# A change to a kernel

A Trainium2 kernel in raw Bass. Each change is traced through the code before it is run; then its result is given, and at the end why.

## The inputs

From the reference program:

~~~python
D_MODEL = 1024
BATCH = 1
SEQ = 1024
DEPTH = 2
N_HEADS_A = 8
HEAD_DIM = 64
WIDTH_A = N_HEADS_A * HEAD_DIM
N_IDX_HEADS = 8
IDX_DIM = 32
TOPK_MAX = 256
Q_BLOCK = 128
IDX_SCALE = (N_IDX_HEADS ** -0.5) * (IDX_DIM ** -0.5)
N_GROUPS_B = 8
GROUP_DIM_B = 64
WIDTH_B = N_GROUPS_B * GROUP_DIM_B
CHUNK = 128
IN_SPLITS = (WIDTH_A, HEAD_DIM, HEAD_DIM, N_IDX_HEADS * IDX_DIM, IDX_DIM, N_IDX_HEADS, WIDTH_B, WIDTH_B)
IN_WIDTH = WIDTH_A + 2 * HEAD_DIM + N_IDX_HEADS * IDX_DIM + IDX_DIM + N_IDX_HEADS + 2 * WIDTH_B
CONV_WIDTH = 31
D_FF = 4 * D_MODEL
ROPE_THETA = 10000.0
EPS = 1e-6
N_EVEN = (DEPTH + 1) // 2
N_ODD = DEPTH // 2
kernel_name = "hybrid_dsa_gmlp_conformer_block"
_drawn_inputs = setup_inputs
def setup_inputs(seed: int = 0) -> dict:
    key = jax.random.key(seed)
    ks = jax.random.split(key, 24)
    f32 = jnp.float32
    nrm = lambda k, shape, scale: jax.random.normal(k, shape, f32) * scale
    gain = lambda k, shape: 1.0 + 0.05 * jax.random.normal(k, shape, f32)
    x = jax.random.normal(ks[0], (BATCH, SEQ, D_MODEL), f32)
    offs = jax.random.randint(ks[1], (BATCH, 1), 0, 1024, dtype=jnp.int32)
    positions = (offs + jnp.arange(SEQ, dtype=jnp.int32)[None, :]).astype(jnp.int32)
    return {
        "x": x,
        "positions": positions,
        "ev_g_norm": gain(ks[2], (N_EVEN, D_MODEL)),
        "ev_w_in": nrm(ks[3], (N_EVEN, D_MODEL, IN_WIDTH), D_MODEL ** -0.5),
        "ev_g_q": gain(ks[4], (N_EVEN, HEAD_DIM)),
        "ev_g_k": gain(ks[5], (N_EVEN, HEAD_DIM)),
        "ev_g_kidx": gain(ks[6], (N_EVEN, IDX_DIM)),
        "ev_g_vb": gain(ks[7], (N_EVEN, WIDTH_B)),
        "ev_w_s": nrm(ks[8], (N_EVEN, N_GROUPS_B, CHUNK, CHUNK), 0.5 * CHUNK ** -0.5),
        "ev_b_s": 1.0 + nrm(ks[9], (N_EVEN, N_GROUPS_B, CHUNK), 0.05),
        "ev_w_out": nrm(ks[10], (N_EVEN, WIDTH_A + WIDTH_B, D_MODEL), (WIDTH_A + WIDTH_B) ** -0.5),
        "od_g_norm": gain(ks[11], (N_ODD, D_MODEL)),
        "od_w_pw1": nrm(ks[12], (N_ODD, D_MODEL, 2 * D_MODEL), D_MODEL ** -0.5),
        "od_w_dw": nrm(ks[13], (N_ODD, CONV_WIDTH, D_MODEL), CONV_WIDTH ** -0.5),
        "od_b_dw": nrm(ks[14], (N_ODD, D_MODEL), 0.01),
        "od_g_conv": gain(ks[15], (N_ODD, D_MODEL)),
        "od_w_pw2": nrm(ks[16], (N_ODD, D_MODEL, D_MODEL), D_MODEL ** -0.5),
        "ff_g_norm": gain(ks[17], (DEPTH, D_MODEL)),
        "ff_w1": nrm(ks[18], (DEPTH, D_MODEL, D_FF), D_MODEL ** -0.5),
        "ff_w2": nrm(ks[19], (DEPTH, D_FF, D_MODEL), 0.5 * D_FF ** -0.5),
    }
def setup_inputs(seed=0):
    import zlib
    import numpy as np
    out = dict(_drawn_inputs(seed))
    spreads = {}
    factors = {'ev_g_q': 8.0,
     'ev_g_k': 8.0,
     'ev_g_kidx': 5.064,
     'ev_g_vb': 7.143,
     'od_b_dw': 6.855,
     'ev_b_s': 4.107,
     'od_g_norm': 3.249,
     'od_g_conv': 3.043}
    for name, (base, spread) in spreads.items():
        noise = np.random.default_rng([zlib.crc32(name.encode()), seed]).standard_normal(out[name].shape)
        drawn = base * np.exp(spread * noise) if base else spread * noise
        out[name] = __import__('jax').numpy.asarray(drawn.astype(out[name].dtype))
    for name, factor in factors.items():
        out[name] = (out[name] * factor).astype(out[name].dtype)
    return out
~~~

## The kernel

This version passes the check below. Parts that the changes do not touch are left out, as marked.

~~~python
from contextlib import ExitStack
import numpy as np
import concourse.bass as bass
from concourse import mybir
ALU = mybir.AluOpType
ACT = mybir.ActivationFunctionType
F32 = mybir.dt.float32
F32R = mybir.dt.float32r
I32 = mybir.dt.int32
BF16 = mybir.dt.bfloat16
AX_X = mybir.AxisListType.X
P = 128
# ... lines 13 to 15 left out
HALF = 512
# ... lines 17 to 40 left out
STAGES = [("wout", 0, WOUT, 8), ("ff0", 0, FF0, 64), ("wout", 1, WOUT, 8), ("pw1", 0, PW1, 16),
          ("ff0", 1, FF0, 64), ("pw1", 1, PW1, 16),
# ... lines 43 to 47 left out
    _n += _count
NUNIT = _n
AHEAD = 3
NORM_AT, Q_AT = (3, 2), 6
CAT_AT = ((2, 5), (1, 4))
LAST_CAT_AT = 7
def cats_at(half, a):
    t, h = a // 8, a % 8
    found = [(t - 1, g) for g in range(2) if h == CAT_AT[half][g] and t % 4]
    if h == LAST_CAT_AT and t % 4 == 3:
        found.append((t, 0))
    return found
IN_FLIGHT = (4, 2)
KEYS_TURN = {(5, 3): 0, (6, 1): 1, (6, 7): 2, (7, 6): 3, (19, 1): 4, (20, 1): 5, (21, 1): 6, (22, 1): 7}
QI_TURN = {(7, 2): 2, (8, 6): 3, (20, 7): 4, (24, 0): 5}
LOGIT_PLAN = {8: 4, 9: 4, 10: 4, 11: 4, **{at: 3 for at in range(21, 31)}, 31: 2}
LATE = 6
QI_LATE = {25: 6, 27: 7}
TOPK_PLAN = {11: 1, 12: 1, 13: 1, 14: 1, 15: 1, 18: 1, 24: 1, 25: 1}
TOPK_BESIDE = (12, 13, 14, 15, 20, 21, 22, 23)
LEFT_OUT = P // 8
assert sum(TOPK_PLAN.values()) + len(TOPK_BESIDE) == LEFT_OUT
TOPK_ALONE = (26, 26, 27, 27, 28, 29, 30)
TOPK_BEHIND = [4 * LEFT_OUT + 2 * n for n in range(len(TOPK_ALONE), ROUNDS - LEFT_OUT)]
TOPK_HEADS = [n in (12, 14, 15, 16, 17, 18, 20, 21, 22) for n in range(64)]
assert sum(TOPK_HEADS) == len(TOPK_BEHIND)
STEPS_01 = 2 * (LEFT_OUT + ROUNDS)
KEY_TILES = (4, 5, 6, 7)
BY_SIGN = (6, 7)
KEY_BITS = 31
# ... lines 78 to 85 stand in the diff
X_SQUARES = {9: (0, 1), 10: (2, 3, 4), 11: (5, 6, 7)}
SPATIAL_AT = {(14, -1): 0, (15, -1): 1, (16, -1): 2, (19, -1): 3, (26, 0): 4, (27, 2): 5, (28, 2): 6, (29, -1): 7}
Q_FIRST = (29, -1)
SLOTS_AT = {(29, 2): 0, (29, 5): 1, (30, 0): 2, (30, 3): 3, (30, 6): 4, (31, 0): 5, (31, 3): 6, (31, 6): 7}
QI_ROTATE = {4: 2, 6: 3, 19: 4, 20: 5, 27: 6, 28: 7}
Q_ROTATE = {8: 0, 11: 1, 29: 2, 31: 3}
LOGIT_TILES = [(t, h, c0, min(c0 + HALF, P * (t + 1))) for t in range(2, 8) for h in range(IH)
               for c0 in range(0, P * (t + 1), HALF)]
def chunk_of(s):
    return ORDER[s // 16][s // 4 % 4]
def processed(s):
    return {3: 4, 4: 3}.get(s, s)
def step_of(c, t):
    return 16 * (t // 4) + 4 * ORDER[t // 4].index(c) + t % 4
def turned_at(half, a):
    if a in (32, 33, 34) and half:
        return 32 if a == 32 else None
    b = a - 2 if half else a - 1 if a <= HEADS else a - 3
    first = 32 * half if half or a <= HEADS else HEADS
    return b if first <= b < 32 * half + 32 else None
def summed_at(half, a):
    if a in (34, 35) and half:
        return 32 if a == 34 else None
    b = a - 3 if half else a - 2 if a <= HEADS + 1 else a - 4
    first = 32 * half if half or a <= HEADS + 1 else HEADS
    return b if first <= b < 32 * half + 32 else None
def slots_of(half):
    return range(32 * half, 32 * half + 36 - half)
def units_behind(s):
    return {0: (s + 4, s + 5), 1: (s + 5,), 2: (s + 5,), 3: ()}[s % 4] if 4 <= s < NSTEP - 4 else ()
# ... lines 116 to 126 left out
def transposition_groups():
    groups = []
    for s in range(NSTEP):
        for _, _, kind, t in events(s):
            if kind in ("k", "qi"):
                groups += [(kind, t, g) for g in range(1 + (kind == "qi"))]
    for half in range(2):
# ... lines 134 to 146 left out
    return {key: n for n, key in enumerate(groups)}
# ... lines 148 to 152 left out
UPS = {("ff0", 0): 0, ("ff0", 1): 32, ("ff1", 0): 64, ("ff1", 1): 64 + 8 * SOLO}
# ... lines 154 to 174 left out
def loads_of(m):
    return [n for n, load in enumerate(W_LOADS) if load[0] == m]
# ... lines 177 to 187 left out
CONV_IN = {("ff0", 1): "conv0", ("ff1", 0): "conv1"}
# ... lines 189 to 202 left out
    bank = BANK_OF_TILE[half][CONV_ORDER[half][n][1]]
# ... lines 204 to 228 left out
def build(nc, x_t, positions, inv_freq, weights, gains, g_head, g_vb, w_s, b_s, w_dw, out_t):
    with ExitStack() as ctx:
        base = (nc.sbuf_base + 31) // 32 * 32
        def put(name, at, shape, dt=F32):
            size = int(np.prod(shape[1:])) * 4
            return nc.alloc_sbuf_tensor_at(name, shape, dt, offset=base + at), at + size
        KB = 1024
        h_buf, _ = put("h_buf", 0, [P, 2, KT, HALF], F32R)
        hid_buf, _ = put("hid_buf", 32 * KB, [P, 2, KT, HALF], F32R)
        first_p, _ = put("first_p", 32 * KB, [P, 2, KT, HALF])
        w_buf, _ = put("w_buf", 64 * KB, [P, 2, KT, HALF], F32R)
        raw, _ = put("raw", 96 * KB, [P, 2, KT, P])
        xt0, _ = put("xt0", 104 * KB, [P, KT, HALF])
        xt1, _ = put("xt1", 120 * KB, [P, KT, HALF])
# ... lines 243 to 249 left out
        pos_i, _ = put("pos_i", at_pos, [P, 8], I32)
# ... lines 251 to 253 left out
        for half in range(2):
# ... lines 255 to 261 left out
        q_tok, _ = put("q_tok", 120 * KB, [P, 8, HEADS, HD])
        x_in, _ = put("x_in", 120 * KB, [P, KT, HALF])
# ... lines 264 to 279 left out
        early, _ = put("early", a, [P, 2, KT, P])
        qi_t6, _ = put("qi_t6", a, [P, IH, P], F32R)
        qi_t7, _ = put("qi_t7", 120 * KB, [P, IH, P], F32R)
        late_tmp, _ = put("late_tmp", 124 * KB, [P, 2, HALF])
# ... lines 284 to 292 left out
        gain, a = put("gain", a, [P, 6, KT])
        gh, at_half = put("gh", a, [P, HD + 2 * KH])
        minus_half, end_half = put("minus_half", at_half, [P, HEADS])
        wdw, a = put("wdw", a, [P, KT, CONV])
        assert end_half <= a
        small, a = put("small", a, [P, 176])
        at_sums = a
        sq_ring, a = put("sq_ring", a, [P, 2, HALF])
        sq_sum, a = put("sq_sum", a, [P, HALF])
        again = a
        qi_t0, a = put("qi_t0", again, [P, IH, P], F32R)
        qi_t1, _ = put("qi_t1", at_sums, [P, IH, P], F32R)
        qi_t = [None, None, qi_t0, qi_t1, qi_t0, qi_t1, qi_t6, qi_t7]
        qi_stack, a = put("qi_stack", a, [P, IH, 3, ID], F32R)
        ws, a = put("ws", a, [P, GROUPS, P])
        rope_tables, a = put("rope_tables", a, [P, 2, 8, KH])
        sin, cos = rope_tables[:, 0], rope_tables[:, 1]
        ki_t, a = put("ki_t", a, [P, SEQ], F32R)
        late_rope, _ = put("late_rope", a, [P, HALF])
        gvb, a = put("gvb", a, [P, HALF])
        end_z = a
        a_tok0, _ = put("a_tok0", again, [P, HALF])
        rms_bc, a = put("rms_bc", again, [P, HALF])
        tri_up, _ = put("tri_up", a, [P, P])
        diag_buf, a = put("diag_buf", a, [P, HALF])
        at_t_ring = a
        t_ring, a = put("t_ring", a, [P, 2, HALF])
        mask2, _ = put("mask2", a, [P, 3 * P])
        s_ring, a = put("s_ring", a, [P, 2, HALF])
        conv_bc, a = put("conv_bc", a, [P, HALF])
# ... lines 323 to 329 stand in the diff
        b_f32, _ = put("b_f32", 0, [P, 2, KT, HALF])
        pair_hid, _ = put("pair_hid", 32 * KB, [P, 2, KT, HALF])
        h_second, _ = put("h_second", 136 * KB, [P, KT, HALF])
        h_first, at = put("h_first", 136 * KB + KT * (CONV - 1 + HALF) * 4, [P, KT, HALF])
        b_kept, at = put("b_kept", at, [P, 4, HALF])
        w_more, at = put("w_more", at_t_ring, [P, 2, 2, 4, P])
        w_sum, _ = put("w_sum", at, [P, 2, 2, 4, P])
        w_kept, _ = put("w_kept", at_sums, [P, 2, 2, 4, P])
        q_t1 = nc.alloc_sbuf_tensor_at("q_t1", [P, HEADS, P], F32R, offset=base + at_t_ring)
        q_t = [q_t0, q_t1]
        assert max(a + 2 * KB, end_z) + base <= nc.sbuf_usable_end, (a, end_z)
        x_kept = nc.dram_tensor("x_kept", (P, KT, HALF), F32)
        diag = diag_buf[:]
        def yflat(k, at):
            return y_buf[:, k, bass.ds(at, HALF)]
        def scaled_tap(n):
            return (tap_early if n < sum(PW1_POOL) else u_ring)[:, n % 2]
# ... lines 347 to 358 stand in the diff
        top8 = [small[:, 28:36], small[:, 36:44]]
        row_sum = [small[:, 44:52], small[:, 52:60]]
        neg_max = small[:, 60:64]
        r_inv = small[:, 64:72]
        vsum = small[:, 72:74]
        st_k = small[:, 74:78].rearrange("p (a b) -> p a b", a=2)
        r_k = pool_var[:, 4:8].rearrange("p (a b) -> p a b", a=2)
        r_v = pool_var[:, 8:10]
        w_idx = [small[:, 80 + 8 * n:88 + 8 * n] for n in range(4)]
        r_q = small[:, 112:176].rearrange("p (t h) -> p t h", t=8)
        w_tile = [raw[:, n].rearrange("p (a k) n -> p a k n", a=2) for n in range(2)] + [w_more[:, n] for n in range(2)]
        x_slot = [[x_in[:, k] for k in range(KT)],
                  [x_in[:, 4 + k] for k in range(4)] + [b_tok[:, k, :] for k in range(4, KT)]]
        def sem(name):
            return ctx.enter_context(nc.semaphore(name))
        consts_in = sem("consts_in")
        rope_in = sem("rope_in")
        far_up = sem("far_up")
        early_in = [sem("early_in0"), sem("early_in1")]
        consts_up = sem("consts_up")
        rope_up = sem("rope_up")
        rope_arg = sem("rope_arg")
        x_in_full = [sem(f"x_in_full{n}") for n in range(KT)]
        gains_in = sem("gains_in")
        ws_up = sem("ws_up")
        qi_done = sem("qi_done")
        q_done = sem("q_done")
        landed = [sem("landed0"), sem("landed1")]
        hi_up = sem("hi_up")
        first_lo = sem("first_lo")
# ... lines 389 to 428 left out
        key_signed = sem("key_signed")
        key_next = sem("key_next")
        key_counted = sem("key_counted")
# ... lines 432 to 462 left out
        dve_chain = sem("dve_chain")
# ... lines 464 to 467 left out
        PREP = {name: n for n, name in enumerate(PREPS)}
        STATS = ["z0", "z1", "ff0_0", "pw1_0", "ff0_1", "conv0", "pw1_1", "ff1_0", "conv1", "ff1_1"]
        STAT = {name: n for n, name in enumerate(STATS)}
        BCS = [s for s in STATS if s[0] != "z"]
        BC = {name: n for n, name in enumerate(BCS)}
        OPERAND = {("ff0", 0): (h_buf, hid_buf), ("pw1", 0): (h_buf, None), ("ff0", 1): (hid_buf, h_buf),
# ... lines 474 to 489 left out
        def logits_of(a, n):
            if a < 32:
                return psum[:, logit_banks(a), 0:n]
            return psum[:, logit_banks(a):logit_banks(a) + 2, :].rearrange("p b n -> p (b n)")[:, 0:n]
# ... lines 494 to 504 left out
        def relu_of(n):
            if n < LOGITS[4]:
                return psum[:, logit_bank(n), :]
# ... lines 508 to 517 left out
        def product_bank(g):
            return psum[:, g % 4 + (4 if term_of(g) in (A12, S1, S4) else 0), :]
# ... lines 520 to 549 left out
        def _(sp):
# ... lines 551 to 629 left out
            for n, (m, block_index, late) in enumerate(W_LOADS):
# ... lines 631 to 651 left out
        def _(pe):
# ... lines 653 to 656 left out
            def sums_by_token(sums, bank=7):
                for j in range(HT):
                    mm = nc.tensor.matmul(psum[:, bank, j:j + 1], sums[:, j * P:(j + 1) * P], ones[:, 0:1],
                                          start=True, stop=True)
                mm.then_inc(stat_up, 1)
            def broadcast_rms():
                mm = nc.tensor.matmul(psum[:, 7, :], ones[:], diag, start=True, stop=True)
                mm.then_inc(stat_bc, 1)
            def transpose_group(key, parts):
# ... lines 666 to 671 left out
                for dst, src in parts(psum[:, 4 + n % 3, :]):
# ... lines 673 to 675 left out
            nc.tensor.matmul(psum[:, 6, 0:P], ones[:], tri[:], start=True, stop=True).then_inc(far_up, 1)
            def project(s):
# ... lines 678 to 692 left out
                acc = psum[:, bank_of(s), 0:n]
# ... lines 694 to 715 left out
            def index_logits(n):
# ... lines 717 to 723 left out
                nc.tensor.matmul(psum[:, logit_bank(n), 0:c1 - c0], qi_t[t][0:3 * ID, h, :], ki_t[0:3 * ID, c0:c1],
                                 start=True, stop=True).then_inc(logit_up, 1)
            def spatial(t):
# ... lines 727 to 731 left out
                for g in range(GROUPS):
                    mm = nc.tensor.matmul(psum[:, 7, g * GD:(g + 1) * GD], ws[:, g, :], qz[:, g * GD:(g + 1) * GD],
# ... lines 734 to 763 left out
            def scores(a):
# ... lines 765 to 782 left out
                for c0 in range(0, P * (t + 1), HALF):
                    c1 = max(min(c0 + HALF, P * (t + 1)), c0 + 2 * P)
                    dst = psum[:, logit_banks(a) + c0 // HALF, 0:c1 - c0]
# ... lines 786 to 799 left out
            def values(a):
# ... lines 801 to 806 left out
                for b in range(t + 1):
                    mm = nc.tensor.matmul(psum[:, 7, h * HD:(h + 1) * HD], slot(pt_buf, a, P * (t + 1))[:, b * P:(b + 1) * P],
# ... lines 809 to 826 left out
            def gated_half(m, slot):
                pe.wait_ge(lo_up, 32 + m + 1)
                cols = slice(slot * P, (slot + 1) * P)
                for k in range(4, KT):
                    products(psum[:, slot, :], w_buf[:, 0, k, cols], w_buf[:, 1, k, cols],
# ... lines 832 to 843 left out
            def unit(m, slot, operand, ready=None, ready_at=0, logits=()):
# ... lines 845 to 847 left out
                for k in range(KT):
# ... lines 849 to 851 left out
                    mm = products(psum[:, slot, :], w_buf[:, 0, k, cols], w_buf[:, 1, k, cols],
# ... lines 853 to 857 left out
            def attended_half(m, slot, logits=()):
                cols = slice(slot * P, (slot + 1) * P)
                for k in range(4):
                    mm = products(psum[:, slot, :], w_buf[:, 0, k, cols], w_buf[:, 1, k, cols],
# ... lines 862 to 892 left out
            def mlp(stage, half, operand, hidden):
# ... lines 894 to 896 left out
                for q in chunks_of(stage):
# ... lines 898 to 903 left out
                    if q == 3 and (stage, half) == ("ff0", 0):
# ... lines 905 to 913 left out
                    elif q == 3 and (stage, half) == ("ff0", 1):
                        after = conv_rms_jobs(0)
                    units(down, 8, hidden, hid_lo, CREDIT + ups + 8 * q, after)
            for name, half, _, count in STAGES:
# ... lines 918 to 930 left out
                elif name in ("ff0", "ff1"):
# ... lines 932 to 959 left out
        def _(pool):
# ... lines 961 to 973 left out
            def split_lo(w, src, dst_hi, dst_lo, done=lo_up):
                pool.wait_ge(hi_up, w + 1)
                nc.gpsimd.tensor_tensor(dst_lo, src, dst_hi.bitcast(F32), ALU.subtract).then_inc(done, 1)
            chain = [3]
            def link(ins):
                chain[0] += 1
                ins.then_inc(pool_chain, 1)
                pool.wait_ge(pool_chain, chain[0])
# ... lines 982 to 985 left out
            def rope(x, t, heads, d):
# ... lines 987 to 995 left out
                T(x[:, :, 0:h], x[:, :, 0:h], other[:, :, 0:h], ALU.subtract)
                link(T(x[:, :, h:d], x[:, :, h:d], other[:, :, h:d], ALU.add))
            def index_queries(s, t):
# ... lines 999 to 1007 left out
                T(qi_stack[:, :, 1, :], q, qi_stack[:, :, 0, :].bitcast(F32), ALU.subtract).then_inc(qi_done, 1)
# ... lines 1009 to 1094 left out
            def mlp(stage, half, hidden):
                first, ups = FIRST[stage, half], UPS[stage, half]
                for q in chunks_of(stage):
                    def hidden_lo(i, r):
# ... lines 1099 to 1101 left out
                        nc.gpsimd.tensor_tensor(flat(hidden, 1, k), s_ring[:, r % 2],
                                                flat(hidden, 0, k).bitcast(F32), ALU.subtract).then_inc(hid_lo, 1)
# ... lines 1104 to 1113 left out
            def swish_lo(half, dst):
                def job(i, r):
# ... lines 1116 to 1118 left out
                    nc.gpsimd.tensor_tensor(flat(dst, 1, k), v_ring[:, r % 2], flat(dst, 0, k).bitcast(F32),
                                            ALU.subtract).then_inc(act_lo, 1)
                return job
            for name, half, _, count in STAGES:
                first = FIRST[name, half]
                if name in ("ff0", "ff1"):
# ... lines 1125 to 1156 left out
        def _(act):
            chain = [0]
            def link(ins):
                chain[0] += 1
                ins.then_inc(act_chain, 1)
                act.wait_ge(act_chain, chain[0])
# ... lines 1163 to 1192 left out
            def evacuate(s):
                half, c, j = s // 16, chunk_of(s), s % 4
                t = 4 * half + j
                src, r = psum[:, bank_of(s), 0:CHUNK_COLS[c]], r_tok[:, t:t + 1]
# ... lines 1197 to 1199 left out
                if c == KV:
# ... lines 1201 to 1206 left out
                    keys = src[:, K0:QI0].rearrange("p (a d) -> p a d", a=2)
                    for n, (at, d) in enumerate(((0, HD // 2), (HD // 2, ID // 2))):
                        nc.scalar.activation(junk[:, n * HD:n * HD + 2 * d].rearrange("p (a d) -> p a d", a=2),
                                             keys[:, :, at:at + d], ACT.Square, scale=r,
                                             accum_out=st_k[:, t % 2, n:n + 1])
# ... lines 1212 to 1223 left out
                else:
# ... lines 1225 to 1228 left out
                    nc.scalar.activation(src, qz[:], ACT.Square, accum_out=vsum[:, t % 2:t % 2 + 1]
                                         ).then_inc(z_read, 1)
            def keys_out(t):
                act.wait_ge(tr_up, TR["k", t, 0] + 1)
                bank, cols = psum[:, 4 + TR["k", t, 0] % 3, :], slice(t * P, (t + 1) * P)
# ... lines 1234 to 1236 left out
            def index_queries_out(t):
                for g in range(2):
# ... lines 1239 to 1246 left out
                    nc.scalar.copy(qi_t[t][0:3 * ID, 4 * g:4 * g + 4, :].rearrange("p h n -> p (h n)"),
                                   psum[0:3 * ID, 4 + n % 3, :]).then_inc(tr_read, 1)
            def relu(n):
# ... lines 1250 to 1257 left out
                nc.scalar.activation(relu_of(n)[:, 0:c1 - c0], psum[:, logit_bank(n), 0:c1 - c0], ACT.Relu
# ... lines 1259 to 1267 left out
            def bank_out(key, dst, rows=slice(0, P), cols=HALF):
                n = TR[key]
                act.wait_ge(tr_up, n + 1)
                return nc.scalar.copy(dst, psum[rows, 4 + n % 3, 0:cols])
            def cat(t, g):
                j, n = t % 4, TR["cat", t, g]
                act.wait_ge(tr_up, n + 1)
                nc.scalar.copy(hid_buf[:, 0, branch_rows(g), j * P:(j + 1) * P],
                               psum[:, 4 + n % 3, :].rearrange("p (k n) -> p k n", k=4)).then_inc(cat_hi, 1)
                act.wait_ge(cat_hi, 2 * t + g + 1)
                act.sem_inc(tr_read, 1)
            def queries(t):
                for g in range(2):
# ... lines 1281 to 1283 left out
                    nc.scalar.copy(dst, psum[:, 4 + n % 3, :].rearrange("p (h n) -> p h n", h=4)).then_inc(tr_read, 1)
            def attention_slot(a, half=0):
                slots = IN_FLIGHT[half]
                t, h = a // 8, a % 8
                if a < 32 * half + 32:
# ... lines 1289 to 1302 left out
                    nc.scalar.activation(slot(p_buf, a, n), logits, ACT.Exp, bias=bias_of(a), scale=-1.0,
                                         accum_out=row_sum[t % 2][:, h:h + 1]).then_inc(exp_up, 1)
# ... lines 1305 to 1410 left out
                def job(i, r):
                    for j in jobs:
                        if j:
                            j(i, r)
                return job
            def conv_squares(half):
                def job(i, r):
                    k = 4 * i + r
                    act.wait_ge(conv_step, CONV * KT)
                    act.wait_ge(conv_sum, CREDIT + k - 1)
                    nc.scalar.activation(v_ring[:, r % 2], flat(c_buf, None, k), ACT.Square).then_inc(conv_sq, 1)
                def late_job(i, r):
                    done = sum(SQUARED_AT[1][:4 * i + r])
                    for n in range(done, done + SQUARED_AT[1][4 * i + r]):
                        ct = SQUARED[1][n]
                        if ct in ON_POOL:
                            act.wait_ge(conv_pool, POOL_TAPS.index((ON_POOL[ct] - 1, ct)) + 1)
                        else:
                            act.wait_ge(conv_step, taps_before(1) + CONV_ORDER[1].index((CONV - 1, ct)) + 1)
                        act.wait_ge(conv_sum, CREDIT + 8 + n - 1)
                        nc.scalar.activation(v_ring[:, n % 2], flat(c_buf, None, ct), ACT.Square).then_inc(conv_sq, 1)
                return late_job if half else job
            def key_unit(unit):
                if unit == 0:
                    act.wait_ge(key_signs_up, 1)
                    for t in BY_SIGN:
                        nc.scalar.activation(score[t][:], score[t][:], ACT.Copy,
                                             scale=key_sign[:, t - 4:t - 3]).then_inc(key_signed, 1)
                for n in range(keys_before(unit), keys_before(unit + 1)):
                    act.wait_ge(key_next, n + 1)
# ... lines 1441 to 1449 stand in the diff
                    def hidden_hi(i, r):
                        k = 4 * i + r
                        n = ups + 8 * q + k
                        act.wait_ge(unit_read, first + 16 * q + k + 1)
                        act.wait_ge(hid_lo, CREDIT + n - 1)
                        nc.scalar.activation(s_ring[:, r % 2], t_ring[:, r % 2], ACT.Square).then_inc(squared, 1)
                        wait_apart(act, squared, CREDIT + n + 1, passed_s)
                        nc.scalar.activation(flat(hidden, 0, k), s_ring[:, r % 2], ACT.Copy).then_inc(hid_hi, 1)
                    squares = None
                    if q == SOLO - 1 and (stage, half) == ("ff1", 0):
                        act.wait_ge(act_lo, CREDIT + 8)
                        squares = conv_squares(1)
                    if q == 0 and (stage, half) == ("ff1", 0):
                        done = sum(PW1_POOL + PW2_POOL)
                        units(first, 8, hidden_hi, taps=FF1_POOL[:8], taps_from=done)
                        units(first + 8, 8, taps=FF1_POOL[8:], taps_from=done + sum(FF1_POOL[:8]))
# ... lines 1466 to 1472 stand in the diff
                    late = q == SOLO - 1 and (stage, half) == ("ff1", 0)
                    units(first + 16 * q, 8, both(hidden_hi, squares), unrolled=late)
                    job = None
                    if q == chunks_of(stage)[-1]:
                        if (stage, half) == ("ff0", 0):
                            queries(4)
                        down = first + 16 * q + 8
                        job = both(final(down, half, *following) if following else None,
                                   swish(1, hid_buf) if (stage, half) == ("ff1", 0) else None)
                    units(first + 16 * q + 8, 8, job, last=(q == SOLO - 1 and (stage, half) == ("ff1", 1)))
            def keep_second(i, r):
                k = 4 * i + r
                nc.scalar.activation(h_second[:, k, :], flat(xt[1], None, k), ACT.Copy, scale=gflat(G_FF1, k)
                                     ).then_inc(h_second_up, 1)
            for name, half, _, count in STAGES:
                first = FIRST[name, half]
                if (name, half) == ("wout", 0):
                    attention(0)
                if (name, half) == ("wout", 1):
                    attention(1)
                if name == "wout" and half == 0:
                    prepare = final(first, half, "ff0_0", G_FF0, h_buf)
                    for m in range(9):
                        if m < 8:
                            split_main(m + AHEAD, (m + AHEAD) % 4, 15 + (m + AHEAD) // 2)
                            relu(late_logits(m)[0])
                        if m:
                            prepare((m - 1) // 4, (m - 1) % 4)
                        if m < 8:
                            for n in late_logits(m)[1:]:
# ... lines 1503 to 1528 left out
                else:
                    if (name, half) == ("ff0", 1):
# ... lines 1531 to 1533 left out
                    mlp(name, half, OPERAND[name, half][1],
                        {("ff0", 1): ("pw1_1", G_OD, hid_buf)}.get((name, half)))
# ... lines 1536 to 1596 left out
        def _(dve):
            V = nc.vector
            chain = [0]
            def link(ins):
                chain[0] += 1
                ins.then_inc(dve_chain, 1)
                dve.wait_ge(dve_chain, chain[0])
            def rsqrt(dst, v, n):
                y, a = st_y[:, 0:n], st_a[:, 0:n]
                link(V.tensor_scalar(y.bitcast(I32), v.bitcast(I32), 1, None, ALU.logical_shift_right))
                link(V.tensor_scalar(y.bitcast(I32), y.bitcast(I32), -1.0, float(0x5F3759DF), ALU.mult, ALU.add))
# ... lines 1608 to 1612 left out
            def rms_of(name, dst):
                dve.wait_ge(stat_up, STAT[name] + 1)
                link(V.tensor_scalar(st_v[:, 0:HT], psum[:, 7, 0:HT], 1.0 / D, EPS, ALU.mult, ALU.add))
# ... lines 1616 to 1623 left out
            def rms_spread(name, dst):
                dve.wait_ge(stat_bc, BC[name] + 1)
                link(V.tensor_copy(dst[:], psum[:, 7, :]))
            def clear_sum():
                link(V.memset(sq_sum[:], 0.0))
            def prep_low(n, k, src, dst, g):
                dve.wait_ge(prep_hi, n + 1)
                V.scalar_tensor_tensor(out=flat(dst, 1, k), in0=src, scalar=gflat(g, k),
                                       in1=flat(dst, 0, k).bitcast(F32), op0=ALU.mult, op1=ALU.subtract
# ... lines 1633 to 1638 left out
            def add_x_squares(half, k):
# ... lines 1640 to 1643 left out
                acc, square = psum[:, 7, :], (tmp if half else sq_ring)[:, k % 2]
# ... lines 1645 to 1652 left out
            def rms_x(half):
# ... lines 1654 to 1656 left out
                V.tensor_scalar(st_v, psum[:, 2 if half else 7, 0:HT], 1.0 / D, EPS, ALU.mult, ALU.add).then_inc(x_var, 1)
            dve.sem_inc(conv_sum, CREDIT)
            dve.wait_ge(far_up, 1)
            link(V.scalar_tensor_tensor(out=far[:], in0=tri[:], scalar=1 / NEG, in1=psum[:, 6, 0:P],
# ... lines 1661 to 1663 left out
            V.tensor_tensor(wb[:, 1, :, cols], src, wb[:, 0, :, cols].bitcast(F32), ALU.subtract).then_inc(second_lo, 1)
# ... lines 1665 to 1685 left out
            link(V.tensor_scalar(turns, turns, MAGIC, None, ALU.subtract))
# ... lines 1687 to 1696 left out
            def process_keys(s, t, n):
# ... lines 1698 to 1702 left out
                for m, at in enumerate((slice(0, HD // 2), slice(HD // 2, KH))):
# ... lines 1704 to 1711 left out
                V.tensor_tensor(y[:, 0], y[:, 0], other[:, 0], ALU.subtract)
# ... lines 1713 to 1721 left out
                for stack, src, end in stacks:
                    d = src.shape[2]
                    ins = V.tensor_tensor(stack[:, 2:end], src[:, None].broadcast_to([P, end - 2, 2, d]),
                                          stack[:, 0:end - 2].bitcast(F32), ALU.subtract)
# ... lines 1726 to 1738 left out
            def gate_v(t):
                dve.wait_ge(spat_up, t + 1)
                groups = psum[:, 7, :].rearrange("p (g d) -> p g d", g=GROUPS)
                link(V.tensor_tensor(groups, groups, bs[:][:, :, None].broadcast_to([P, GROUPS, GD]), ALU.add))
                V.tensor_tensor(b_tok[:, t, :], b_tok[:, t, :], psum[:, 7, :], ALU.mult).then_inc(spat_used, 1)
            def index_scores(n):
# ... lines 1745 to 1747 left out
                sums = psum[:, 6:8, :].rearrange("p b n -> p (b n)") if t >= LATE else scores
# ... lines 1749 to 1755 left out
                if n + 1 == LOGITS[t + 1]:
                    dve.wait_ge(logit_used, n + 1)
                    last = scores[:, P * t:P * (t + 1)]
                    if t == 2:
                        link(V.tensor_tensor(last, last, far[:], ALU.subtract))
# ... lines 1761 to 1768 left out
                wait_apart(dve, topk_step, done + 1 + z, passed_v)
                V.match_replace(out=s, in_to_replace=top8[z], in_values=s, imm_value=TAKEN).then_inc(topk_step, 1)
            def topk(tiles, done):
                for step in (topk_maxima, topk_take):
                    for z in range(len(tiles)):
                        step(z, tiles, done)
            def topk_in_parts(tiles, done):
                return [lambda step=step, z=z: step(z, tiles, done)
                        for step in (topk_maxima, topk_take) for z in range(len(tiles))]
            def start_keys():
                for z, t in enumerate(KEY_TILES):
                    link(V.tensor_scalar(key_tmp[:, 0:P * (t + 1)], score[t][:], 0.0, 0.0, ALU.is_ge, ALU.add,
                                         accum_out=key_count[:, z:z + 1]))
                link(V.tensor_scalar(key_sign, key_count, TOPK - 0.5, 2.0, ALU.is_gt, ALU.mult))
                V.tensor_scalar(key_sign, key_sign, 1.0, None, ALU.subtract).then_inc(key_signs_up, 1)
                dve.wait_ge(key_signs_up, 1)
                for z, t in enumerate(KEY_TILES):
                    n = P * (t + 1)
                    V.tensor_scalar(key_less[:, z:z + 1], key_sign[:, z:z + 1], (n + 1) / 2 - TOPK, -(n + 1) / 2,
                                    ALU.mult, ALU.add)
                    V.tensor_scalar(key_over[:, z:z + 1], key_sign[:, z:z + 1], float(n + 1 - 2 * TOPK), -1.0,
                                    ALU.mult, ALU.add)
                    V.tensor_scalar(key_base[:, z:z + 1], key_sign[:, z:z + 1], n / 2, TOPK - n / 2, ALU.mult, ALU.add)
                V.tensor_scalar(key_turned, key_sign, -0.5, 0.5, ALU.mult, ALU.add)
                for z, t in enumerate(KEY_TILES):
                    if t not in BY_SIGN:
                        V.tensor_scalar(score[t][:], score[t][:], key_sign[:, z:z + 1], None, ALU.mult)
                link(V.memset(key_cand.bitcast(F32), 2.0))
                dve.sem_inc(key_next, 1)
            def next_cand(n, zs):
# ... lines 1799 to 1805 stand in the diff
                link(V.scalar_tensor_tensor(out=key_cand[:, zs], in0=key_cut[:, zs], scalar=after, in1=key_cand[:, zs],
                                            op0=ALU.bitwise_xor, op1=ALU.bitwise_xor))
                if zs.start:
                    dve.sem_inc(key_next, 1)
            def count_keys(z, bound, counts):
                t = KEY_TILES[z]
                marks = key_tmp[:].bitcast(BF16)[:, SEQ * (z % 2):SEQ * (z % 2) + P * (t + 1)]
                return V.tensor_scalar(marks, score[t][:], bound, key_less[:, z:z + 1], ALU.is_ge,
                                       ALU.add, accum_out=counts[:, z:z + 1])
            def key_bit(n):
                if n:
                    next_cand(n - 1, slice(2, 4))
                for z in range(2):
                    ins = count_keys(z, key_cand[:, z:z + 1].bitcast(F32), key_count)
                link(ins)
                next_cand(n, slice(0, 2))
            def key_values():
                next_cand(KEY_BITS - 1, slice(2, 4))
                cand = key_cand.bitcast(F32)
                link(V.scalar_tensor_tensor(out=key_low, in0=cand, scalar=SMALLEST, in1=cand, op0=ALU.is_ge, op1=ALU.mult))
                link(V.scalar_tensor_tensor(out=key_high, in0=key_low, scalar=NEXT_UP, in1=key_low, op0=ALU.mult, op1=ALU.add))
                for z in range(len(KEY_TILES)):
                    ins = count_keys(z, key_high[:, z:z + 1], key_count)
                    if z % 2:
                        link(ins)
                link(V.tensor_tensor(key_gap, key_high, key_low, ALU.subtract))
                link(V.tensor_scalar(key_reach, key_count, 0.0, None, ALU.is_ge))
                link(V.tensor_tensor(key_at, key_reach, key_gap, ALU.mult))
                link(V.tensor_tensor(key_at, key_at, key_low, ALU.add))
                V.tensor_tensor(key_value, key_at, key_sign, ALU.mult)
                link(V.tensor_tensor(key_count, key_count, key_less, ALU.subtract))
            def select_keys(z):
                t = KEY_TILES[z]
                n, one = P * (t + 1), slice(z, z + 1)
                s, ties, ranks = score[t][:], key_tmp[:, 0:n], psum[:, 4:6, :].rearrange("p b n -> p (b n)")[:, 0:n]
                tie = [key_tie[:, at:at + 1] for at in range(4)]
                if t in BY_SIGN:
                    dve.wait_ge(key_counted, len(BY_SIGN) * KEY_BITS)
                link(V.tensor_scalar(ties, s, key_at[:, one], BIG, ALU.is_equal, ALU.mult))
                V.tensor_scalar(s, s, key_sign[:, one], key_value[:, one], ALU.mult, ALU.is_le)
                link(V.tensor_tensor_scan(ranks, ties, ties, 0.0, ALU.add, ALU.max))
                link(V.tensor_scalar(tie[0], ranks[:, n - 1:n], 1 / BIG, None, ALU.mult))
                V.scalar_tensor_tensor(out=tie[1], in0=tie[0], scalar=key_reach[:, one], in1=key_count[:, one],
                                       op0=ALU.mult, op1=ALU.subtract)
                link(V.tensor_scalar(tie[2], tie[0], key_turned[:, one], key_base[:, one], ALU.mult, ALU.add))
                link(V.scalar_tensor_tensor(out=tie[3], in0=tie[1], scalar=key_sign[:, one], in1=tie[2], op0=ALU.mult,
# ... lines 1852 to 1854 left out
                V.scalar_tensor_tensor(out=s, in0=s, scalar=BIG, in1=ties, op0=ALU.mult, op1=ALU.subtract
                                       ).then_inc(key_done, 1)
                dve.wait_ge(key_done, z + 1)
            def key_unit(unit):
# ... lines 1859 to 1862 left out
                if unit in KEYS_DONE_AT:
                    if KEYS_DONE_AT[unit] == 0:
                        key_values()
                    select_keys(KEYS_DONE_AT[unit])
            def split_queries(t):
# ... lines 1868 to 1872 left out
                V.scalar_tensor_tensor(out=stack[:, :, 1, :], in0=q_tok[:, t], scalar=-(HD ** -0.5),
                                       in1=stack[:, :, 0, :].bitcast(F32), op0=ALU.mult, op1=ALU.subtract
                                       ).then_inc(q_split, 1)
            def cat(t, g):
# ... lines 1877 to 1879 left out
                V.tensor_tensor(hid_buf[:, 1, branch_rows(g), cols],
                                psum[:, 4 + n % 3, :].rearrange("p (k n) -> p k n", k=4),
                                hid_buf[:, 0, branch_rows(g), cols].bitcast(F32), ALU.subtract
                                ).then_inc(cat_lo, 1)
            def normalise(t):
# ... lines 1885 to 1887 left out
                V.tensor_tensor(a_tok_of(t)[:].rearrange("p (n d) -> p n d", n=HEADS),
                                psum[:, 7, :].rearrange("p (n d) -> p n d", n=HEADS),
# ... lines 1890 to 1900 left out
            def attention_slot(a, half=0):
# ... lines 1902 to 1907 left out
                if t >= 2:
                    V.tensor_tensor_reduce(out=slot(s_buf, a, n), in0=logits,
                                           in1=(mask2 if t == 2 else score[t])[:], scale=1.0,
                                           scalar=-NEG, op0=ALU.add, op1=ALU.min, accum_out=m
# ... lines 1912 to 1928 left out
            for s in range(NSTEP):
# ... lines 1930 to 1946 left out
                alone = [4 * LEFT_OUT + 2 * n for n, at in enumerate(TOPK_ALONE) if at == s]
# ... lines 1948 to 1992 left out
            def add_residual(first, half):
                def job(i, r):
# ... lines 1995 to 2001 left out
                    V.tensor_tensor(x, x, psum[:, r, :], ALU.add).then_inc(unit_read, 1)
# ... lines 2003 to 2008 left out
            def convolve(half, first_step, end_step):
                for n in range(first_step, end_step):
                    k, ct = CONV_ORDER[half][n]
                    acc, before = psum[:, CONV_BANK + BANK_OF_TILE[half][ct], :], tap_before_in_bank(half, n)
# ... lines 2013 to 2050 left out
            def low_activations(v, z):
                dve.wait_ge(b_hi, 2 * v + z + 1)
                at = b_tiles(v, z)
                V.tensor_tensor(h_buf[:, 1, at, :], b_source(v, z), h_buf[:, 0, at, :].bitcast(F32), ALU.subtract
                                ).then_inc(b_lo, 1)
            def low_weights(m):
                dve.wait_ge(w_hi, m + 1)
                V.tensor_tensor(w_pair(m, 1), w_source(m), w_pair(m, 0).bitcast(F32), ALU.subtract).then_inc(w_lo, 1)
            def sum_weights(m):
# ... lines 2060 to 2069 left out
                if term in (S1, S3):
                    ins = V.tensor_tensor(dst, tiles[0], tiles[1], ALU.add if term == S1 else ALU.subtract)
                elif term == S2:
                    ins = V.tensor_tensor(dst, dst, tiles[0], ALU.subtract)
                else:
                    ins = V.tensor_tensor(dst, tiles[0], dst, ALU.subtract)
                ins.then_inc(w_summed, 1)
            def normalise_inputs():
                dve.wait_ge(h_second_up, KT)
                for k in range(KT):
                    V.tensor_tensor(h_second[:, k, :], h_second[:, k, :], rms_bc[:], ALU.mult).then_inc(h_second_up, 1)
                dve.wait_ge(h_first_in, 16)
                for k in range(KT):
                    V.scalar_tensor_tensor(out=h_first[:, k, :], in0=h_first[:, k, :], scalar=gflat(G_FF1, k),
                                           in1=rms_kept[:], op0=ALU.mult, op1=ALU.mult).then_inc(h_first_up, 1)
            def mlp(stage, half, following):
                first, ups = FIRST[stage, half], UPS[stage, half]
                name = name_of(stage, half)
                conv = CONV_IN.get((stage, half))
                conv_half = int(half == 0)
                rms_diag(name)
                rms_spread(name, rms_bc)
                if (stage, half) == ("ff1", 0):
                    link(V.tensor_copy(rms_kept[:], rms_bc[:]))
                if (stage, half) == ("ff0", 1):
                    dve.wait_ge(y_up, CREDIT + 9)
                if conv:
                    dve.wait_ge(consts_in, CONSTS_IN + 16)
                    dve.wait_ge(y_up, CREDIT + 9 * (conv_half + 1))
                for q in chunks_of(stage):
                    up, down = first + 16 * q, first + 16 * q + 8
                    def relu_scaled(i, r):
                        k = 4 * i + r
                        n = ups + 8 * q + k
                        dve.wait_ge(unit_up, up + k + 1)
                        dve.wait_ge(squared, CREDIT + n - 1)
# ... lines 2106 to 2112 stand in the diff
                            else:
                                add_residual(down, half)((r - 8) // 4, r % 4)
                            key_unit(16 * q + r)
                        continue
                    if late and q == 0:
                        for r in range(16):
                            if r < 8:
                                relu_scaled(r // 4, r % 4)
                            else:
                                add_residual(down, half)((r - 8) // 4, r % 4)
                            done = FF1_FROM + sum(FF1_TAPS[:r])
                            convolve(1, done, done + FF1_TAPS[r])
                        continue
                    if conv and not late and q < 3:
                        for r in range(16):
                            done = 16 * q + r
                            if r < 8:
                                relu_scaled(r // 4, r % 4)
                            else:
                                add_residual(down, half)((r - 8) // 4, r % 4)
                            convolve(0, CONV * KT * done // CONV_UNITS, CONV * KT * (done + 1) // CONV_UNITS)
                        continue
                    if late:
                        link(V.memset(c_sum[:], 0.0))
                    if late:
                        squares = conv_squares(1)
                        for r in range(8):
                            relu_scaled(r // 4, r % 4)
                            done = FF1_FROM + sum(FF1_TAPS[:16 + r])
                            convolve(1, done, done + FF1_TAPS[16 + r])
# ... lines 2143 to 2150 left out
                    if q == chunks_of(stage)[-1]:
# ... lines 2152 to 2156 left out
                        if (stage, half) == ("ff0", 0):
# ... lines 2158 to 2181 left out
            for name, half, _, count in STAGES:
# ... lines 2183 to 2188 left out
                if name == "wout" and half == 0:
                    clear_sum()
                    residual, n0 = add_residual(first, half), KT * PREP["ff0_0"]
                    for m in range(9):
                        if m:
                            residual((m - 1) // 4, (m - 1) % 4)
                        for at, n in enumerate(late_logits(m) if m < 8 else range(4)):
# ... lines 2196 to 2218 left out
                elif name == "pw1":
                    rms_diag(f"pw1_{half}")
                    rms_spread(f"pw1_{half}", rms_bc)
                    def scale_pair(part):
                        def job(i, r):
# ... lines 2224 to 2226 left out
                            V.tensor_tensor((t_ring, s_ring)[r % 2][:, r // 2], psum[:, r, :], rms_bc[:], ALU.mult
# ... lines 2228 to 2244 left out
                else:
                    mlp(name, half, {("ff0", 1): ("pw1_1", G_OD, hid_buf)}.get((name, half)))
            def sum_activations(v, z):
# ... lines 2248 to 2266 left out
                V.tensor_tensor(dst, left, right, ALU.subtract).then_inc(b_sum, 1)
# ... lines 2268 to 2344 left out
~~~

## The check

Each version is built for the chip and then run in the instruction-level simulator with its race detector on. The run must end, and the outputs must be finite and agree with the reference within bounds. A version can fail by a data race, a semaphore race, a deadlock, NaN or inf, wrong values, a read of memory that it has not written, or a refusal by the build. The simulator fills memory that was never written with NaN and refuses most reads of bytes that still belong to an earlier tile.

## Change 1, to the kernel above

~~~diff
--- before.py
+++ after.py
@@ -78,8 +78,9 @@
 BIG = 2.0 ** 100
 SMALLEST = 2.0 ** -126
 NEXT_UP = 2.0 ** -24 * (1 + 2.0 ** -10)
-KEY_AT = [0] + [1 + (at % 5 == 4) for at in range(26)] + [0] * 5
-KEYS_DONE_AT = {27: 0, 28: 1, 29: 2, 30: 3}
+KEY_UNITS = 48
+KEY_AT = [0] + [int(at % 4 > 0) for at in range(42)] + [0] * 5
+KEYS_DONE_AT = {43: 0, 44: 1, 45: 2, 46: 3}
 assert sum(KEY_AT) == KEY_BITS
 def keys_before(unit):
     return sum(KEY_AT[:unit])
@@ -323,7 +324,7 @@
         c_sum, a = put("c_sum", a, [P, HALF])
         key_tmp, _ = put("key_tmp", a - 4 * KB, [P, SEQ])
         keys, at = put("keys", a, [P, 56])
-        key_bits, _ = put("key_bits", at, [P, 2, 4], I32)
+        key_bits, _ = put("key_bits", at, [P, 4], I32)
         tap_early, _ = put("tap_early", a, [P, 2, HALF])
         a_tok, a = put("a_tok", a, [P, HALF])
         rms_kept, _ = put("rms_kept", a, [P, HALF])
@@ -347,12 +348,13 @@
         def gflat(g, k):
             return gain[:, g, bass.ds(k, 1)]
         psum = nc.alloc_psum_tensor("psum", [P, 8, HALF], F32)
-        (key_sign, key_less, key_over, key_count, key_low, key_high, key_reach, key_gap, key_at, key_value, key_base,
-         key_turned) = (keys[:, 4 * n:4 * n + 4] for n in range(12))
+        (key_sign, key_less, key_over, key_low, key_high, key_reach, key_gap, key_at, key_value, key_base,
+         key_turned) = (keys[:, 4 * n:4 * n + 4] for n in range(11))
+        key_count, key_cut = psum[:, 7, HALF - 8:HALF - 4], psum[:, 7, HALF - 4:HALF].bitcast(I32)
         key_tie = keys[:, 48:56]
-        key_marks = [psum[:, 4 + 2 * z:6 + 2 * z, :].rearrange("p b n -> p (b n)")[:, 0:P * (t + 1)]
-                     for z, t in enumerate(BY_SIGN)]
-        key_cand, key_cut = key_bits[:, 0], key_bits[:, 1]
+        key_marks = [psum[:, 4:6, :].rearrange("p b n -> p (b n)")[:, 0:P * (t + 1)] for t in BY_SIGN]
+        key_signs = psum[:, 6, 0:4]
+        key_cand = key_bits[:]
         pos_f = small[:, 0:8]
         r_tok = small[:, 8:16]
         st_v, st_y, st_a = small[:, 16:20], small[:, 20:24], small[:, 24:28]
@@ -1441,9 +1443,11 @@
                     if n == 0:
                         act.wait_ge(key_signed, len(BY_SIGN))
                     for z, t in enumerate(BY_SIGN):
+                        if z:
+                            act.wait_ge(key_counted, len(BY_SIGN) * n + z)
                         nc.scalar.activation(key_marks[z], score[t][:],
                                              ACT.Sign, bias=key_cand[:, t - 4:t - 3].bitcast(F32), scale=-1.0,
-                                             accum_out=key_count[:, t - 4:t - 3]).then_inc(key_counted, 1)
+                                             accum_out=key_signs[:, t - 4:t - 3]).then_inc(key_counted, 1)
             def mlp(stage, half, hidden, following):
                 first, ups = FIRST[stage, half], UPS[stage, half]
                 for q in chunks_of(stage):
@@ -1466,7 +1470,7 @@
                         continue
                     if q == 3 and (stage, half) == ("ff0", 1):
                         squares = conv_squares(0)
-                    if (stage, half) == ("ff0", 0) and q < 2:
+                    if (stage, half) == ("ff0", 0) and 16 * q < KEY_UNITS:
                         units(first + 16 * q, 8, both(hidden_hi, lambda i, r: key_unit(16 * q + 4 * i + r)), unrolled=True)
                         units(first + 16 * q + 8, 8, lambda i, r: key_unit(16 * q + 8 + 4 * i + r), unrolled=True)
                         continue
@@ -1799,7 +1803,7 @@
                 bit, after = 1 << (KEY_BITS - 1 - n), (1 << (KEY_BITS - 1 - n)) >> 1
                 if zs.start:
                     dve.wait_ge(key_counted, len(BY_SIGN) * (n + 1))
-                    link(V.tensor_tensor(key_gap[:, zs], key_count[:, zs], key_over[:, zs], ALU.subtract))
+                    link(V.tensor_tensor(key_gap[:, zs], key_signs[:, zs], key_over[:, zs], ALU.subtract))
                     link(V.tensor_scalar(key_cut[:, zs], key_gap[:, zs], 0.0, float(bit), ALU.is_gt, ALU.mult))
                 else:
                     link(V.tensor_scalar(key_cut[:, zs], key_count[:, zs], 0.0, float(bit), ALU.is_lt, ALU.mult))
@@ -2106,7 +2110,7 @@
                         V.scalar_tensor_tensor(out=t_ring[:, r % 2], in0=psum[:, r, :], scalar=0.0, in1=rms_bc[:],
                                                op0=ALU.max, op1=ALU.mult).then_inc(unit_read, 1)
                     late = (stage, half) == ("ff1", 0)
-                    if (stage, half) == ("ff0", 0) and q < 2:
+                    if (stage, half) == ("ff0", 0) and 16 * q < KEY_UNITS:
                         for r in range(16):
                             if r < 8:
                                 relu_scaled(r // 4, r % 4)
~~~

### Trace

1. The diff, hunk by hunk.
- Constants: new `KEY_UNITS = 48`; `KEY_AT` spread over 48 units; `KEYS_DONE_AT` moves to units 43 to 46.
- `key_bits` shrinks from `[P, 2, 4]` to `[P, 4]` I32 and is now `key_cand` alone.
- `key_count` moves to `psum[:, 7, 504:508]`, `key_cut` to `psum[:, 7, 508:512]` as I32. Both `key_marks` share banks 4:6. New `key_signs = psum[:, 6, 0:4]`. The `keys` views shift by one name.
- ScalarE `key_unit`: new wait on `key_counted` for z = 1; `accum_out` goes to `key_signs`.
- ScalarE `mlp`: key units run for q = 0, 1, 2.
- VectorE `next_cand`: reads `key_signs` for slice 2:4.
- VectorE `mlp`: key units run for q = 0, 1, 2.

2. Counts. `KEY_AT` has 1 + 42 + 5 = 48 entries. Of `at` 0 to 41, the multiples of 4 are 0, 4, ..., 40, which is 11, so the sum is 31 = `KEY_BITS`. Unit 0 has no bit, unit 1 (at 0) none, unit 2 runs bit 0, unit 42 (at 41) runs bit 30. Unit 43 runs `key_values()` and `select_keys(0)`. `16 * q < 48` holds for q = 0, 1, 2 on both engines, and the highest index, 47, lies inside the list. The unpacking has 11 names for `range(11)`, columns 0:44, below `key_tie` at 48:56.

3. Semaphores on ScalarE. `key_counted` rises by 2 per bit. For n = 0, z = 1 the wait is 1, met by z = 0 of that bit. For n = 15 it is 31, for n = 30 it is 61, each time 2n + 1, the count after z = 0 completes. One engine increments it, so the value has one meaning. Is the z = 0 write of bit n + 1 to banks 4:5 ordered after the z = 1 write of bit n? ScalarE waits `key_next >= n + 2`. VectorE increments that in `next_cand(n, slice(2, 4))` after `wait_ge(key_counted, 2 * (n + 1))`. The chain orders them.

4. `key_signs`, writer and reader. ScalarE writes columns t − 4 = 2 and 3 of bank 6. VectorE reads `key_signs[:, 2:4]` after the `key_counted` wait; columns 0:2 are never read. The read is inside `link`, so it is complete before `sem_inc(key_next, 1)` lets ScalarE write again. Bank 6 is thus used by one engine at a time. The last read, in `key_values`, waits for 62.

5. Bank 7 against ScalarE. Before the change `key_marks[1]` covered banks 6:8; now ScalarE's key work touches banks 4, 5 and 6 only. VectorE's counting in `key_bit` writes bank 7 while ScalarE works on 4 to 6, which are different banks. `select_keys` writes `ranks` in banks 4:6 at unit 43, after the wait for 62 in `key_values`, so the marks are finished.

6. Operand legality. The Trainium skill, "PSUM — Partial Sum Buffer", allows VectorE and ScalarE writes of 4-byte dtypes, and at most one tensor input from PSUM per VectorE instruction. `key_count`, `key_signs` are F32 and `key_cut` is I32. `tensor_tensor(key_gap, key_signs, key_over)` has one PSUM input. `tensor_scalar(key_cut, key_count, ...)` has one. The xor has `in0=key_cut` in PSUM and `in1=key_cand` in SBUF: one. In `key_values`, `tensor_tensor(key_count, key_count, key_less)` has one. In `select_keys`, `in1=key_count[:, one]` is the only PSUM input of its instruction. Whether an accumulator output may lie in PSUM is not stated for VectorE in the Trainium skill; no printed line shows a refusal.

7. First write and lifetime of `key_count`. `start_keys` writes columns 504 to 507 through `accum_out`, each linked, then reads all four for `key_sign`. Can another writer of bank 7 step in? The printed ones are `sums_by_token`, `broadcast_rms` (the whole bank), `values`, and the late `index_scores` sums in banks 6:8 on VectorE itself. The call site of `start_keys` is left out. Inside `start_keys` the value lives for five instructions only. Afterwards `count_keys` rewrites columns 504, 505 in every `key_bit` before `next_cand(n, slice(0, 2))` reads them, and `key_values` rewrites all four at unit 43. `key_cut` is written and read inside one `next_cand`. So a broadcast between `start_keys` and unit 2 destroys nothing that is read later.

8. Is the `start_keys` write ordered against TensorE on bank 7? It needs `score[4..7]`, hence the late `index_scores` in the `wout` 0 loop, so it comes after those and after VectorE's own reads of banks 6:8. The next TensorE write is `sums_by_token` for `ff0_0` to columns 0:HT, which depends on `sq_sum`, summed by VectorE. If `start_keys` precedes `rms_diag("ff0_0")` but follows the last add to `sq_sum`, that matmul could overlap it in bank 7. If it is unit 0 of VectorE's `key_unit`, it follows `rms_spread`, whose wait on `stat_bc` and linked copy end TensorE's use of the bank. ScalarE's `key_unit(0)` waits on `key_signs_up`, and `KEY_AT[0] = 0`, which fits the second placing. The lines that decide this, 1859 to 1862, are left out.

9. Extension to q = 2. The keys now occupy banks 4 to 7 until unit 46. The matmul units write `psum[:, slot, :]`, and VectorE reads `psum[:, r, :]` with r = 0 to 3. The special jobs printed for `("ff0", 0)` are at `q == 3` on TensorE and at `chunks_of(stage)[-1]` on ScalarE and VectorE (`queries(4)`, reading banks 4 + n % 3). The `continue` skips nothing for q = 2 if the last chunk is 3, which the `q == 3` test indicates. The transposes at q = 3 write banks 4 and 6; their waits are left out. `select_keys(3)` at unit 46 ends with `dve.wait_ge(key_done, z + 1)`, and VectorE's `unit_read` for unit 47 and later follows it. The unit matmuls of q = 3 reuse slots that VectorE must first release, which places TensorE's later work behind the selection. The masks in `score` of tiles 5 to 7 are read in `attention(1)`, which follows `ff0` 0 in `STAGES`.

10. SBUF. `key_bits` gets smaller. `keys`, `key_tmp` alias `tap_early`, `c_sum` and `conv_bc`, which belong to the `pw1` and convolution stages after `ff0` 0, so the longer use ends before them.

11. Weighing. No certain fault appears in the printed lines. The possible ones are an overlap with TensorE in bank 7 at `start_keys` and a refusal of a PSUM accumulator output. The riskiest new printed access is the shared `key_marks` in banks 4:6, closed by `act.wait_ge(key_counted, len(BY_SIGN) * n + z)` and the `key_next` chain. The forecast is a pass.

Verdict before the run: it passes the check (chance of passing: 72 in 100).

### Result

The version passed the check. It also gave the right result on a Trainium2 chip.

## Why change 1 passed

A near version failed with a data race:

~~~text
PsumBankConflict: PSUM bank conflict (core 0): Activation WRITE(psum) and the earlier DVE READ(psum) both use PSUM bank 7, partitions 0-31, and nothing orders them: the earlier instruction is DVE instruction #504 and engine Activation is only synchronized with DVE instructions through #500.
[cut]
~~~

From that version to this one:

~~~diff
--- before.py
+++ after.py
@@ -353,6 +353,6 @@
         key_count, key_cut = psum[:, 7, HALF - 8:HALF - 4], psum[:, 7, HALF - 4:HALF].bitcast(I32)
         key_tie = keys[:, 48:56]
-        key_marks = [psum[:, 6 - 2 * z:8 - 2 * z, :].rearrange("p b n -> p (b n)")[:, 0:P * (t + 1)]
-                     for z, t in enumerate(BY_SIGN)]
+        key_marks = [psum[:, 4:6, :].rearrange("p b n -> p (b n)")[:, 0:P * (t + 1)] for t in BY_SIGN]
+        key_signs = psum[:, 6, 0:4]
         key_cand = key_bits[:]
         pos_f = small[:, 0:8]
@@ -1444,7 +1444,9 @@
                         act.wait_ge(key_signed, len(BY_SIGN))
                     for z, t in enumerate(BY_SIGN):
+                        if z:
+                            act.wait_ge(key_counted, len(BY_SIGN) * n + z)
                         nc.scalar.activation(key_marks[z], score[t][:],
                                              ACT.Sign, bias=key_cand[:, t - 4:t - 3].bitcast(F32), scale=-1.0,
-                                             accum_out=key_count[:, t - 4:t - 3]).then_inc(key_counted, 1)
+                                             accum_out=key_signs[:, t - 4:t - 3]).then_inc(key_counted, 1)
             def mlp(stage, half, hidden, following):
                 first, ups = FIRST[stage, half], UPS[stage, half]
@@ -1802,5 +1804,5 @@
                 if zs.start:
                     dve.wait_ge(key_counted, len(BY_SIGN) * (n + 1))
-                    link(V.tensor_tensor(key_gap[:, zs], key_count[:, zs], key_over[:, zs], ALU.subtract))
+                    link(V.tensor_tensor(key_gap[:, zs], key_signs[:, zs], key_over[:, zs], ALU.subtract))
                     link(V.tensor_scalar(key_cut[:, zs], key_gap[:, zs], 0.0, float(bit), ALU.is_gt, ALU.mult))
                 else:
~~~

The change puts `key_count` and `key_cut` in bank 7, which VectorE reads and writes in every `key_bit`. After `next_cand(n - 1, slice(2, 4))` does `dve.sem_inc(key_next, 1)`, ScalarE starts bit n while VectorE goes on with `count_keys` and `next_cand(n, slice(0, 2))`. Nothing orders those two stretches, so ScalarE must stay out of bank 7. It does: `key_marks` lies in `psum[:, 4:6, :]` and `accum_out` goes to `key_signs = psum[:, 6, 0:4]`. VectorE reads bank 6 only after the `key_counted` wait and before the next `key_next`.

The rule is in the Trainium skill, "PSUM — Partial Sum Buffer": two engines on one bank and quadrant collide even at disjoint columns. The message applies the same rule.

The near version broke it twice. Its `accum_out=key_count[:, t - 4:t - 3]` wrote columns 506 and 507 of bank 7, and its marks for z = 0 covered banks 6:8, 896 columns, 384 of them in bank 7. The message reports an Activation write against an earlier DVE read in bank 7, with synchronisation only through #500 and the read at #504. The read is likely one in `key_bit` after a `key_next` increment. In the original kernel the marks also reached bank 7, but the counts were in SBUF.

The trace in hindsight. The forecast was right. Step 5 decided it: ScalarE's key work stays in banks 4 to 6 while VectorE counts in bank 7. Steps 3 and 4 closed the shared marks and `key_signs`. Step 7's list of the printed writers of bank 7 is incomplete: `spatial` and `gate_v` also write `psum[:, 7, ...]`. Its conclusion stands, because `key_count` is rewritten before each later read. Step 11 named the shared marks as the riskiest access; the near version's failure was the bank 7 separation of step 5. Step 8 rested on the left-out call site of `start_keys`, step 9 on left-out transpose waits and an inferred last chunk. The pass settles step 8's overlap for the detector. The build and the chip run settle step 6's doubt over a PSUM accumulator output.

To carry over. When small state that one engine updates is moved into spare columns of a PSUM bank, list every other engine's access to that bank over the same period, accumulator outputs and scratch outputs included. Disjoint columns do not separate them: each pair needs a different bank or quadrant, or a semaphore.
